# A change to a kernel

A Trainium2 kernel in raw Bass. Each change is traced through the code before it is run; then its result is given, and at the end why.

## The inputs

From the reference program:

~~~python
D_MODEL = 1024
BATCH = 1
SEQ = 256
DEPTH = 2
N_DENSE = (DEPTH + 1) // 2
N_MOE = DEPTH // 2
MLA_HEADS = 8
MLA_NOPE = 64
MLA_ROPE = 32
MLA_QK = MLA_NOPE + MLA_ROPE
MLA_V = 64
MLA_Q_RANK = D_MODEL // 4
MLA_KV_RANK = D_MODEL // 4
ROPE_BASE = 10000.0
Q_BLOCK = 128
GLA_HEADS = 4
GLA_DK = 64
GLA_DV = 128
GLA_GATE_RANK = 16
GLA_TAU = 16.0
GLA_CHUNK = 16
POOL_WINDOWS = (2, 4, 8, 16)
POOL_GROUP = 128
POOL_WIDTH = 4 * POOL_GROUP
N_BRANCH = 3
BRANCH_WIDTH = 512
D_FF = 2816
N_EXPERTS = 8
TOP_K = 2
D_EXPERT = 1408
EPS = 1e-6
IN_SPLITS = (MLA_Q_RANK, MLA_KV_RANK, MLA_ROPE,
             GLA_HEADS * GLA_DK, GLA_HEADS * GLA_DK, GLA_HEADS * GLA_DV, GLA_GATE_RANK, GLA_HEADS * GLA_DV,
             POOL_WIDTH, N_BRANCH * D_MODEL)
D_IN = sum(IN_SPLITS)
kernel_name = 'hybrid_mla_gla_pool_gated_moe'
_drawn_inputs = setup_inputs
def setup_inputs(seed: int = 0) -> dict:
    key = jax.random.key(seed)
    ks = jax.random.split(key, 32)
    f32 = jnp.float32
    def w(k, shape, fan_in):
        return jax.random.normal(k, shape, f32) * fan_in ** -0.5
    def gain(k, shape):
        return 1.0 + 0.05 * jax.random.normal(k, shape, f32)
    x = jax.random.normal(ks[0], (BATCH, SEQ, D_MODEL), f32)
    offset = jax.random.randint(ks[1], (BATCH, 1), 0, 1024, dtype=jnp.int32)
    positions = jnp.arange(SEQ, dtype=jnp.int32)[None, :] + offset
    return {
        'x': x,
        'positions': positions,
        'g_mix': gain(ks[2], (DEPTH, D_MODEL)),
        'w_in': w(ks[3], (DEPTH, D_MODEL, D_IN), D_MODEL),
        'g_cq': gain(ks[4], (DEPTH, MLA_Q_RANK)),
        'w_uq': w(ks[5], (DEPTH, MLA_Q_RANK, MLA_HEADS * MLA_QK), MLA_Q_RANK),
        'g_ckv': gain(ks[6], (DEPTH, MLA_KV_RANK)),
        'w_ukv': w(ks[7], (DEPTH, MLA_KV_RANK, MLA_HEADS * (MLA_NOPE + MLA_V)), MLA_KV_RANK),
        'g_qk_q': gain(ks[8], (DEPTH, MLA_QK)),
        'g_qk_k': gain(ks[9], (DEPTH, MLA_QK)),
        'w_gla_gate_up': w(ks[10], (DEPTH, GLA_GATE_RANK, GLA_HEADS * GLA_DK), GLA_GATE_RANK),
        'b_gla_gate': 0.1 * jax.random.normal(ks[11], (DEPTH, GLA_HEADS * GLA_DK), f32),
        'g_gla_out': gain(ks[12], (DEPTH, GLA_DV)),
        'w_pool': w(ks[13], (DEPTH, len(POOL_WINDOWS), POOL_GROUP, POOL_GROUP), POOL_GROUP),
        'pool_scale': gain(ks[14], (DEPTH, POOL_WIDTH)),
        'w_branch': w(ks[15], (DEPTH, N_BRANCH, BRANCH_WIDTH, D_MODEL), BRANCH_WIDTH),
        'w_out': w(ks[16], (DEPTH, D_MODEL, D_MODEL), D_MODEL),
        'g_ffn': gain(ks[17], (DEPTH, D_MODEL)),
        'w_ffn_gate': w(ks[18], (N_DENSE, D_MODEL, D_FF), D_MODEL),
        'w_ffn_up': w(ks[19], (N_DENSE, D_MODEL, D_FF), D_MODEL),
        'w_ffn_down': w(ks[20], (N_DENSE, D_FF, D_MODEL), D_FF),
        'w_router': w(ks[21], (N_MOE, D_MODEL, N_EXPERTS), D_MODEL),
        'w_exp_gate': w(ks[22], (N_MOE, N_EXPERTS, D_MODEL, D_EXPERT), D_MODEL),
        'w_exp_up': w(ks[23], (N_MOE, N_EXPERTS, D_MODEL, D_EXPERT), D_MODEL),
        'w_exp_down': w(ks[24], (N_MOE, N_EXPERTS, D_EXPERT, D_MODEL), D_EXPERT),
    }
def setup_inputs(seed=0):
    import zlib
    import numpy as np
    out = dict(_drawn_inputs(seed))
    spreads = {}
    factors = {'g_cq': 3.548, 'g_ckv': 2.795, 'g_qk_q': 4.46, 'g_qk_k': 4.525}
    for name, (base, spread) in spreads.items():
        noise = np.random.default_rng([zlib.crc32(name.encode()), seed]).standard_normal(out[name].shape)
        drawn = base * np.exp(spread * noise) if base else spread * noise
        out[name] = __import__('jax').numpy.asarray(drawn.astype(out[name].dtype))
    for name, factor in factors.items():
        out[name] = (out[name] * factor).astype(out[name].dtype)
    return out
~~~

## The kernel

This version passes the check below. Parts that the changes do not touch are left out, as marked.

~~~python
import concourse.bass as bass
from concourse import mybir
from contextlib import ExitStack
import numpy as np
D, T, DEPTH, P = 1024, 256, 2, 128
KD = D // P
TT = T // P
H, NOPE, ROPE, DV = 8, 64, 32, 64
QK = NOPE + ROPE
HALF = ROPE // 2
RANK = D // 4
KR = RANK // P
GH, GDK, GDV, GRANK, GC = 4, 64, 128, 16, 16
TAU = 16.0
LEVELS = 8
WINDOWS = (2, 4, 8, 16)
NG = len(WINDOWS)
NBR, BW = 3, 512
KB = BW // P
DFF, NE, DE = 2816, 8, 1408
# ... lines 21 to 35 left out
UNIT_LOADS = ["G0", "U0", "G1", "U1", "D0", "G2", "U2", "D1", "G3", "U3", "D2", "D3"]
NDENSE = DFF // UF
CAP = 96
# ... lines 39 to 90 left out
    bank, n = AUX[key]
    return bank, AUX_USES[bank] * r + n
SLOT, NSLOT = 3072, 4
# ... lines 94 to 96 left out
PARAMS = [("g_mix", DEPTH * KD), ("g_ffn", DEPTH * KD), ("g_cq", DEPTH * KR), ("g_ckv", DEPTH * KR),
          ("b_gla_gate", DEPTH * 2), ("g_gla_out", DEPTH), ("pool_scale", DEPTH * NG),
          ("g_qk_q", DEPTH), ("g_qk_k", DEPTH)]
PCOL, NPAR = {}, 0
for _n, _k in PARAMS:
    PCOL[_n] = NPAR
    NPAR += _k
LOADS = (["va", "vb", "cq", "ckv", "gq", "gk", "uq", "ukv", "oga", "ogb", "ua", "ub"]
# ... lines 105 to 108 left out
W_IN = {"va": (C_GV, 256), "vb": (C_GV + 256, 272), "cq": (C_Q, 256), "ckv": (C_KV, 288), "gq": (C_GQ, 256), "gk": (C_GK, 256),
# ... lines 110 to 114 left out
SPLIT_NO = {name: i for i, name in enumerate(SPLIT)}
READER = {**{x: x for x in W_IN}, "ckv": "ckv1", "ogb": "og1", "vb": "vb1", **{x: f"b{x[2]}{x[3]}1" for x in BRANCH_LOADS},
          "out2": "w01", "out3": "w11"}
HALF_K = {"oga": 0, "ogb": 1}
# ... lines 119 to 125 stand in the diff
    return [0, 0, mixer, NDENSE * per][segment]
def half_place(j):
    i = j // 2
    half = 0 if UNIT_LOADS[i][0] == "D" else j % 2
    same = [x for x in range(i % NSLOT, len(UNIT_LOADS), NSLOT) if half == 0 or UNIT_LOADS[x][0] != "D"]
    return half, len(same), same.index(i)
NB = 6
QUADS = [f"{a}{hf}" for a in range(TT) for hf in range(2)]
MIX_USES = (["hm00", "hm01", "va", "hm10", "hm11", "vb0", "vb1", "cq", "ckv0", "ckv1", "gq", "lt0", "lt1", "lr", "gk"]
# ... lines 135 to 143 left out
USES = [(L, u) for L in range(DEPTH) for u in MIX_USES]
# ... lines 145 to 147 left out
    for L, name in USES:
# ... lines 149 to 155 left out
def hybrid_trunk(nc, A, out):
# ... lines 157 to 159 left out
    ADD, SUB, MUL, MAX, MIN = ALU.add, ALU.subtract, ALU.mult, ALU.max, ALU.min
    ctx = ExitStack()
    with ctx:
        def sb(name, shape, dt=F32):
            return ctx.enter_context(nc.sbuf_tensor(name, shape, dt))
        def over(*wanted):
            with ExitStack() as tmp:
                return [tmp.enter_context(nc.sbuf_tensor(name, shape, dt)) for name, shape, dt in wanted]
        sems = {}
        def sem(name):
            if name not in sems:
                sems[name] = ctx.enter_context(nc.semaphore(name))
            return sems[name]
        ring = sb("ring", [P, NSLOT, SLOT])
        x_tok = sb("x_tok", [P, TT, D])
        hT, = over(("hT", [P, KD, T], F32))
        hTe, w_hi_last = over(("hTe", [P, TSLOTS, 2, KD, CAP], F32R), ("w_hi_last", [P, 1, SLOT // 2], F32R))
        h_hi = sb("h_hi", [P, KD, T], F32R)
        h_lo = sb("h_lo", [P, KD, T], F32R)
# ... lines 179 to 192 left out
        xn = big[:, 0:TT * D].rearrange("p (a d) -> p a d", a=TT)
        gain = big[:, TT * D:TT * D + D]
# ... lines 195 to 225 left out
        q = qk[0:QK, 0:2048].rearrange("p (h t) -> p h t", h=H)
        k = qk[0:QK, 2048:4096].rearrange("p (h t) -> p h t", h=H)
# ... lines 228 to 231 left out
        rns = sb("rns", [P, 2 * 2 * DEPTH + 2 * DEPTH])
# ... lines 233 to 237 left out
        ident = sb("ident", [P, P])
# ... lines 239 to 243 left out
        grope = sb("grope", [P, 2, DEPTH, ROPE])
        krt = sb("krt", [P, 2, TT, ROPE])
        invf = sb("invf", [P, HALF])
# ... lines 247 to 252 stand in the diff
        sloti = scr[:, PADW:PADW + CAP].bitcast(I32)
        attn = Pr[:, :, :].rearrange("p a j -> p (a j)")[:, 0:4 * T].rearrange("p (c x) -> p c x", c=2)
        attn_far = PT[:, :, :].rearrange("p a j -> p (a j)")[:, 0:2 * T].rearrange("p (c x) -> p c x", c=2)
# ... lines 256 to 263 left out
        def half_inv(L, a):
            x = 4 * DEPTH + 2 * L + a
            return rns[:, x:x + 1]
        def by_row(ap, n):
            return ap.unsqueeze(2).broadcast_to([P, TT, n])
        def every(ap, n):
            return ap.unsqueeze(1).broadcast_to([ap.shape[0], n, T])
# ... lines 271 to 287 left out
        wgu = rows3[0:GRANK, 0:DEPTH, :]
        posi = scr[:, 5 * T:5 * T + TT].bitcast(I32)
        posf = scr[:, 5 * T + TT:5 * T + 2 * TT]
        wr = sb("wr", [P, KD, NE])
# ... lines 292 to 300 left out
        PS = ctx.enter_context(nc.psum_tensor("PS", [P, 8, 512], F32))
# ... lines 302 to 305 left out
        def use(L, name):
            b, n = USE[(L, name)]
            return PS[:, b, :], sem(f"bank_full{b}"), sem(f"bank_free{b}"), n
# ... lines 309 to 315 left out
        def norm_block(w, a, c):
            return 4 * w + (a + 2 * c if w % 2 else 2 * a + c)
# ... lines 318 to 344 left out
        def round_hi(act, u, j, kind, n):
            b, uses = half_buffer(u, j)
            i = j // 2
            half, per, place = half_place(j)
            act.wait_ge(sem(f"half_full{i % NSLOT}{half}"), 16 * (per * n + per * NDENSE * kind + place + 1))
# ... lines 350 to 354 left out
        def rest_lo(dve, u, j):
# ... lines 356 to 359 left out
            dve.tensor_tensor(lo, ring[:, (j // 2) % NSLOT, w0:w0 + words], hi.bitcast(F32), SUB).then_inc(sem(f"lo_ready{b}"), 1)
# ... lines 361 to 377 left out
        def piece_done(eng, L, name, p):
# ... lines 379 to 385 left out
            elif last in GATE_LOADS:
# ... lines 387 to 392 left out
        def piece_of(L, name, p):
            n = PIECE_WORDS[name]
            s, _ = slot_of(L, name)
            return ring[:, s, p * n:(p + 1) * n], m_hi[:, p, 0:n], m_lo[:, p, 0:n]
        block = ctx.enter_context(nc.Block())
# ... lines 398 to 404 stand in the diff
            def mixer_read(L, name):
                if name in SPLIT:
                    sp.wait_ge(sem("m_lo_ready"), piece_no(L, name, PIECES - 1) + 1)
                    return
                _, full, _, n = use(L, LAST_USE[name])
                sp.wait_ge(full, n + 1)
            def unit_read(u, i):
                wait_lo(sp, u, 2 * i + 1)
            def mixer_load(L, name):
                s, _ = slot_of(L, name)
                i = LOADS.index(name)
                if i == NSLOT - 1 and L == 0:
                    sp.wait_ge(use(-1, "par")[1], 1)
                if i >= NSLOT:
                    mixer_read(L, LOADS[i - NSLOT])
                elif L > 0:
                    unit_read(dense_unit(NDENSE - 1), len(UNIT_LOADS) - NSLOT + i)
                def put(src, cols, first=0):
                    kk = src.shape[0] // P
                    dst = ring[:, s, first:first + kk * cols].rearrange("p (k c) -> p k c", k=kk)
                    sp.dma_start(dst, kp(src)).then_inc(sem(f"slot_full{s}"), 16)
# ... lines 426 to 433 stand in the diff
                    kh = HALF_K[name]
                    put(w_in[L, kh * 512:(kh + 1) * 512, c0:c0 + cn], cn)
                elif name in W_IN:
                    c0, cn = W_IN[name]
                    put(w_in[L, :, c0:c0 + cn], cn)
                elif name == "uq":
                    put(w_uq[L], H * QK)
                elif name == "ukv":
                    put(w_ukv[L], H * (NOPE + DV))
                elif name == "pool":
                    dst = ring[:, s, 0:NG * P].rearrange("p (g c) -> p g c", g=NG)
                    sp.dma_start(dst, A["w_pool"][L].rearrange("g p c -> p g c")).then_inc(sem(f"slot_full{s}"), 16)
                elif name[:2] == "br":
                    n, hf = int(name[2]), int(name[3])
                    put(A["w_branch"][L, n, :, hf * 512:(hf + 1) * 512], 512)
                elif name in GATE_LOADS:
                    j, kh = divmod(int(name[1:]), 2)
                    put(w_in[L, kh * 512:(kh + 1) * 512, C_G + j * 512:C_G + (j + 1) * 512], 512)
                else:
                    kh, c = divmod(int(name[3]), 2)
                    put(A["w_out"][L, kh * 512:(kh + 1) * 512, c * 512:(c + 1) * 512], 512)
            def unit_loads(kind, wg, wu, wd, x, uo):
                wg, wu, wd = wg[x], wu[x], wd[x]
                for i, name in enumerate(UNIT_LOADS):
                    s = i % NSLOT
                    g0, gn = GROUPS[int(name[1])]
                    words, _ = half_words(2 * i)
                    if i >= NSLOT:
                        unit_read((kind, uo), i - NSLOT)
                    elif isinstance(uo, int) and uo == 0:
                        mixer_read(kind, LOADS[max(x for x in range(NL) if x % NSLOT == i)])
                    else:
                        unit_read((kind, uo - 1), len(UNIT_LOADS) - NSLOT + i)
                    for half in range(2):
                        dst = ring[:, s, half * words:(half + 1) * words]
                        if name[0] == "D":
                            if half:
                                src = wd[g0 * P:(g0 + gn) * P, :].rearrange("(k p) c -> p k c", p=P)
                                dst = ring[:, s, 0:gn * D].rearrange("p (k c) -> p k c", k=gn)
                                sp.dma_start(dst, src).then_inc(sem(f"half_full{s}0"), 16)
                        else:
                            w = wg if name[0] == "G" else wu
                            rows = slice(half * D // 2, (half + 1) * D // 2)
                            src = w[rows, g0 * P:(g0 + gn) * P].rearrange("(k p) c -> p k c", p=P)
                            sp.dma_start(dst.rearrange("p (k c) -> p k c", k=KD // 2), src).then_inc(sem(f"half_full{s}{half}"), 16)
            for i, name in enumerate(LOADS):
# ... lines 480 to 485 stand in the diff
                          .then_inc(sem("pos_in"), 16)
                    for x, g in enumerate(("g_qk_q", "g_qk_k")):
                        for L in range(DEPTH):
                            sp.dma_start(grope[:, x, L, :], A[g][L:L + 1, NOPE:QK].broadcast_to([P, ROPE]))\
                              .then_inc(sem("grope_in"), 16)
            fg = A["w_ffn_gate"][0].rearrange("k (u c) -> u k c", c=UF)
            fu = A["w_ffn_up"][0].rearrange("k (u c) -> u k c", c=UF)
            fd = A["w_ffn_down"][0].rearrange("(u k) c -> u k c", k=UF)
            unit_loads(0, fg, fu, fd, 0, 0)
            with sp.Fori(1, NDENSE) as i:
# ... lines 496 to 498 left out
            eg, eu, ed = A["w_exp_gate"][0], A["w_exp_up"][0], A["w_exp_down"][0]
            unit_loads(1, eg, eu, ed, 0, 0)
            with sp.Fori(1, NE) as e:
                unit_loads(1, eg, eu, ed, e, e)
            sp.wait_ge(sem("passes_known"), 1)
            npass = sp.value_load(npi[0:1, 0:1], min_val=1, max_val=PASSES)
            with sp.If(npass > 1):
                with sp.Fori(1, npass) as r:
                    with sp.Fori(0, NE) as e:
                        unit_loads(1, eg, eu, ed, e, r * NE + e)
        @block.tensor
        def _(pe):
# ... lines 511 to 519 left out
            def wslot(s, kk, cols):
                return ring[:, s, 0:kk * cols].rearrange("p (k c) -> p k c", k=kk)
# ... lines 522 to 524 left out
            def turn_h(L, which, a, c):
                w = 2 * L + (which == "hf")
                bank, full = begin(L, f"{which}{a}{c}")
                if w == 2 * DEPTH - 1:
# ... lines 529 to 536 stand in the diff
            def spread(w):
                if w == 1:
                    pe.wait_ge(sem("gate_free0"), gate_no(1, 0))
                pe.wait_ge(sem("diag_ready"), w + 1)
                pe.matmul(PS[:, 6, 0:T], ones[:, :], rdiag, start=True, stop=True).then_inc(sem("rnb_full"), 1)
# ... lines 542 to 546 left out
            def by_pieces(L, name, groups, x_hi=h_hi, x_lo=h_lo, k0=0, total=KD, ahead={}, opening={}):
# ... lines 548 to 571 left out
            def token_after_token(L, name, dsts, fulls, x_hi=h_hi, x_lo=h_lo, k0=0, total=KD, between={}, source=None):
                cols = W_IN[name][1] if name in W_IN else 512
                per = PIECE_WORDS[name] // cols
                for a in range(TT):
                    for p in range(PIECES):
# ... lines 577 to 582 left out
                        for k in range(per):
# ... lines 584 to 586 left out
                            t = slice(a * P, (a + 1) * P)
# ... lines 588 to 601 left out
            def zeros(n, b):
                for _ in range(n):
                    pe.matmul(PS[:, b, :], zb[:, :], zb[:, :].unsqueeze(1).broadcast_to([P, 4, P]), start=True, stop=True,
                              skip_group_check=True)
            IDLE_BANK = USE[(-1, "par")][0]
# ... lines 607 to 614 stand in the diff
                if L == 0:
                    turn_h(L, "hm", 0, 0), turn_h(L, "hm", 0, 1)
                    zeros(MORE_ZEROS, IDLE_BANK)
                bank, full = begin(L, "va")
                token_after_token(L, "va", [bank[:, a * 256:(a + 1) * 256] for a in range(TT)], [None, full],
# ... lines 620 to 670 left out
                pe.wait_ge(sem("gu_in"), 16)
# ... lines 672 to 687 left out
                def gate(i, ahead={}):
# ... lines 689 to 691 left out
                    for a in range(TT):
                        groups.append((sem(f"gate_full{a}"), [(PS[:, 6 + a, :], 0, 512, a)]))
# ... lines 694 to 718 left out
                def near(v):
# ... lines 720 to 726 left out
                    for d in range(2):
                        for a in range(1 if v == LEVELS else TT):
                            for c, (bank, full) in enumerate(banks):
                                rows = slice(c * GDK, (c + 1) * GDK)
# ... lines 731 to 738 left out
                                else:
                                    o, half = (2 * d + a) * 64, P if v < LEVELS - 1 else 64
# ... lines 741 to 954 left out
            def first_gather(r, pair, tokens):
                e0, ne = BATCHES[0]
                n = ne * CAP
                for part, rows in enumerate((htok_hi, htok_lo)):
                    done = sem(("htok_hi_ready", "htok_lo_ready")[part])
                    for a in tokens:
                        pe.wait_ge(done, a + 1 if pair < KD // 4 else TT + a + 1)
# ... lines 962 to 968 left out
            def first_gathered(r, pairs):
                pe.wait_ge(sem("first_hi_copied"), KD // 2 * r + pairs)
                pe.wait_ge(sem("first_lo_copied"), KD // 2 * r + pairs)
# ... lines 972 to 1108 left out
        def _(pool):
            step = Chain(pool, sem("pool_step"))
            pool.memset(zb[:], 0.0).then_inc(sem("zeros_ready"), 1)
            pool.memset(ring[:, NSLOT - 1, 0:P], 0.0).then_inc(sem("rows_clear"), 1)
# ... lines 1113 to 1142 left out
            for L in range(DEPTH):
# ... lines 1144 to 1168 left out
                for g, w in enumerate(WINDOWS):
# ... lines 1170 to 1172 left out
                    pool.tensor_tensor(u[:, g, PADW:W], win[:, PADW:W], u[:, g, PADW:W], SUB).then_inc(sem("pooled"), 1)
# ... lines 1174 to 1184 left out
            for a in range(TT):
# ... lines 1186 to 1188 left out
                pool.dma_start(y[:, a, :], x_tok[:, a, :]).then_inc(sem("residual_out"), 16)
# ... lines 1190 to 1213 left out
            for r in range(1, PASSES):
                with pool.If(npass > r):
                    rows_added(r)
# ... lines 1217 to 1231 stand in the diff
                return bank, free
            def freed(L, name):
                _, _, free, n = use(L, name)
                act.wait_ge(free, n + 1)
            def pcol(name, i=0, rows=P):
                return par[0:rows, PCOL[name] + i:PCOL[name] + i + 1]
            def two(ap):
                return ap.rearrange("p (a t) -> p a t", a=2)
# ... lines 1240 to 1246 stand in the diff
                    piece_done(act, L, name, p)
                    raw, hi, _ = piece_of(L, name, p)
                    act.activation(hi, raw, ACT.Copy).then_inc(sem("m_hi_ready"), 1)
            FIRST, LAST = range(PIECES - 1), [PIECES - 1]
            def load_gain(w):
                act.dma_start(gain, A[("g_mix", "g_ffn")[w % 2]][w // 2:w // 2 + 1, :].broadcast_to([P, D])).then_inc(sem("gain_in"), 16)
# ... lines 1253 to 1258 stand in the diff
            def roots(w):
                act.wait_ge(sem("squared"), 2 * w + 2)
                act.activation(inv_rms(w), ssn[:, :], ACT.Sqrt, bias=eps[:, 0:1], scale=1.0 / D).then_inc(sem("rn_ready"), 1)
            def high(w, a, c):
                bank, free = full(w // 2, f"{('hm', 'hf')[w % 2]}{a}{c}")
                x = bank.rearrange("p (k t) -> p k t", t=P)
# ... lines 1265 to 1275 stand in the diff
                act.activation(rnb[:, :], PS[:, 6, 0:T], ACT.Copy).then_inc(sem("rnb_set"), 1)
            def mixer(L):
                w = 2 * L
                if L:
# ... lines 1280 to 1286 stand in the diff
                    bank, free = full(-1, "par")
                    act.activation(par[:, :], bank[:, 0:NPAR], ACT.Copy).then_inc(free, 1)
                    freed(-1, "par")
                    c = PCOL["g_qk_q"]
                    act.activation(par[NOPE:QK, c:c + 2 * DEPTH], ones[NOPE:QK, 0:2 * DEPTH], ACT.Copy).then_inc(sem("gains_ready"), 1)
# ... lines 1292 to 1298 left out
                for a in range(TT):
                    act.activation(latsq[:, a, :], bank[:, a * RANK:(a + 1) * RANK], ACT.Square, scale=inv_rms(w, a),
# ... lines 1301 to 1303 left out
                for a in range(TT):
                    bank, _ = full(L, f"ckv{a}")
                    act.activation(latsq[:, 2 + a, :], bank[:, 0:RANK], ACT.Square, scale=inv_rms(w, a), accum_out=rl[:, 2 + a:3 + a])\
                       .then_inc(sem("latent_squares"), 1)
                act.wait_ge(sem("latent_squares"), 2 * L + 2)
                act.activation(rl[:, :], rl[:, :], ACT.Sqrt, bias=eps[:, 0:1], scale=1.0 / RANK).then_inc(sem("latent_roots"), 1)
                for a in range(TT):
# ... lines 1311 to 1313 left out
                    act.activation(krt[:, 0, a, :], bank[:, RANK:RANK + ROPE], ACT.Copy, scale=inv_rms(w, a)).then_inc(sem("kr_in"), 1)
                act.wait_ge(sem("latent_inverse"), L + 1)
                for a in range(TT):
                    bank, free = full(L, f"ckv{a}")
                    act.activation(latn[:, a, RANK:2 * RANK], bank[:, 0:RANK], ACT.Copy, scale=rl[:, 2 + a:3 + a]).then_inc(free, 1)
# ... lines 1319 to 1336 left out
                def out_gate(i):
# ... lines 1338 to 1340 left out
                    act.activation(th[:, :, :], two(bank), ACT.Tanh, scale=half_inv(L, i)).then_inc(sem("og_tanh"), 1)
# ... lines 1342 to 1354 left out
                act.activation(rk16[:, :], rk16[:, :], ACT.Sqrt, bias=eps[:, 0:1], scale=1.0 / QK).then_inc(sem("qk_roots"), 1)
# ... lines 1356 to 1363 left out
                for x in QUADS:
                    a, hf = int(x[0]), int(x[1])
                    bank, free = full(L, f"tq{x}")
                    act.activation(q[:, 4 * hf:4 * hf + 4, a * P:(a + 1) * P], bank[0:QK, :].rearrange("p (h t) -> p h t", h=4),
                                   ACT.Copy, scale=pcol("g_qk_q", L, QK)).then_inc(free, 1)
                act.wait_ge(sem("z_abs"), L + 1)
                act.activation(ztmp[:, 2:4, :], ztmp[:, 2:4, :], ACT.Exp, scale=-1.0).then_inc(sem("z_step"), 1)
# ... lines 1371 to 1405 left out
                def yt_high(a):
# ... lines 1407 to 1410 left out
                    act.activation(y_parts[1][0][:, :, a * P:(a + 1) * P], bank.rearrange("p (h t) -> p h t", t=P), ACT.Copy,
                                   scale=pcol("g_gla_out", L)).then_inc(sem("yt_hi_ready"), 1)
# ... lines 1413 to 1417 left out
                def exps(h):
                    for a in range(TT):
# ... lines 1420 to 1424 left out
                        ins = act.activation(Pr[:, h % 3, w], Pr[:, h % 3, w], ACT.Exp, bias=nbs[:, h % 2, a:a + 1],
                                             scale=-1.0, accum_out=sums[:, h % 2, a:a + 1])
                    ins.then_inc(sem("exp_done"), 1)
                def turned(h):
# ... lines 1429 to 1432 left out
                    act.activation(PT[:, h % 2, :], bank[:, 0:3 * P], ACT.Copy).then_inc(free, 1)
                def values(i):
                    bank, free = full(L, f"o{i}")
                    act.activation(ys[:, i, :], bank[:, 0:T], ACT.Copy).then_inc(free, 1)
                def pool_out(i):
                    bank, free = full(L, f"pl{i}")
                    for j in range(2):
                        ins = act.activation(ys[:, 2 * KB + 2 * i + j, :], bank[:, j * T:(j + 1) * T], ACT.Copy,
                                             scale=pcol("pool_scale", L * NG + 2 * i + j))
# ... lines 1442 to 1454 left out
                act.activation(rg[:, :, :], rg[:, :, :], ACT.Sqrt, bias=eps[:, 2:3], scale=4.0 / GDV).then_inc(sem("go_roots"), 1)
# ... lines 1456 to 1487 left out
            def dense(u, first=False):
                def gate_up(g):
# ... lines 1490 to 1494 left out
                    act.activation(hid_hi[:, g0:g0 + gn, :], hidf[:, 0:gn, :], ACT.Copy).then_inc(sem("hid_hi_ready"), 1)
# ... lines 1496 to 1515 left out
            def first_tokens(r, pair):
                e0, ne = BATCHES[0]
                act.wait_ge(sem("first_hi_full"), KD // 2 * r + pair + 1)
# ... lines 1519 to 1521 left out
            def rows_out(r, e, n):
# ... lines 1523 to 1532 left out
                act.activation(ye[0:CAP, e % 2, 0:512], PS[0:CAP, 6, :], ACT.Copy, scale=rw[0:CAP, e:e + 1]).then_inc(sem("first_ready"), 1)
            def expert(r, e, n):
                for j in range(HALVES + 1):
                    if j == ESPLIT - 1 and e > 0:
                        rows_out(r, e - 1, n - 1)
                    for what, g in high_after(e, j - ESPLIT):
                        if what == "gu":
# ... lines 1540 to 1545 left out
                            act.activation(sile[:, g % 2, 0:gn * P], PS[0:CAP, 2 * (g % 2), 0:gn * P], ACT.Silu,
                                           scale=rsl[0:CAP, e:e + 1])\
                               .then_inc(sem("sile_ready"), 1)
                        elif what == "tr":
# ... lines 1550 to 1552 left out
                            act.activation(hdT_hi[:, g0:g0 + gn, :], PS[:, 4 + b, 0:gn * CAP].rearrange("p (k c) -> p k c", k=gn),
                                           ACT.Copy).then_inc(sem("hdT_hi_ready"), 1)
# ... lines 1555 to 1558 left out
            def one_pass(r):
# ... lines 1560 to 1562 left out
                if isinstance(r, int):
# ... lines 1564 to 1567 left out
                    act.wait_ge(sem("rn_set"), 2 * DEPTH)
                    act.activation(rsp[:, :, 0], inv_rms(2 * DEPTH - 1), ACT.Copy).then_inc(sem("rsp_ready"), 1)
# ... lines 1570 to 1582 left out
        def _(dve):
# ... lines 1584 to 1630 left out
            def rope_factors():
                dve.wait_ge(sem("rope_tables"), 1)
                dve.wait_ge(sem("grope_in"), 16 * 2 * DEPTH)
                cos, sin = (cs[:, i, :].rearrange("p (a j) -> p a j", a=TT) for i in range(2))
                for L in range(DEPTH):
                    for x in range(2):
                        g = grope[:, x, L, :].rearrange("p (s j) -> p s j", s=2)
                        by_cos, by_sin = (ropes[:, L, x, i, :, :].rearrange("p a (s j) -> p a s j", s=2) for i in range(2))
                        for s in range(2):
                            gs, other = (g[:, i, :].unsqueeze(1).broadcast_to([P, TT, HALF]) for i in (s, 1 - s))
# ... lines 1641 to 1643 left out
            def latent_inverse(L):
# ... lines 1645 to 1647 left out
                dve.tensor_tensor(two_rl, two_rl, inv_rms(2 * L).unsqueeze(1).broadcast_to([P, 2, TT]), MUL)\
# ... lines 1649 to 1654 left out
            def turn_rope(x, tmp, by_cos, by_sin, last):
                for s in range(2):
                    ins = dve.tensor_tensor(tmp[..., s * HALF:(s + 1) * HALF], x[..., (1 - s) * HALF:(2 - s) * HALF],
                                            by_sin[..., s * HALF:(s + 1) * HALF], MUL)
                step(ins)
                step(dve.tensor_tensor(x, x, by_cos, MUL))
# ... lines 1661 to 1674 stand in the diff
                dve.wait_ge(sem("htok_hi_ready"), norm_block(0, 0, 0) + a + 2 * c + 1)
                dve.tensor_tensor(htok_lo[:, a, d], xn[:, a, d], htok_hi[:, a, d].bitcast(F32), SUB).then_inc(sem("htok_lo_ready"), 1)
            def inverse(w):
                dve.wait_ge(sem("rn_ready"), w + 1)
                ins = dve.reciprocal(inv_rms(w), inv_rms(w))
                if w % 2 == 0:
                    step(ins)
                    x = 4 * DEPTH + w
# ... lines 1683 to 1685 left out
            def diagonal(w):
                if w == 0:
                    dve.wait_ge(sem("inv_freq"), HALF)
                for a in range(TT):
                    ins = dve.tensor_scalar(rdiag[:, a * P:(a + 1) * P], ident[:, :], inv_rms(w, a), None, MUL)
                ins.then_inc(sem("diag_ready"), 1)
            def split(L, name, pieces=range(PIECES)):
                for p in pieces:
                    dve.wait_ge(sem("m_hi_ready"), piece_no(L, name, p) + 1)
                    raw, hi, lo = piece_of(L, name, p)
                    dve.tensor_tensor(lo, raw, hi.bitcast(F32), SUB).then_inc(sem("m_lo_ready"), 1)
            FIRST, LAST = range(PIECES - 1), [PIECES - 1]
            def mixer(L):
                w = 2 * L
                if L:
                    split(L, "va")
# ... lines 1702 to 1704 left out
                def x_dense(a, c):
                    x = x_tok[:, a, c * 512:(c + 1) * 512]
                    dve.scalar_tensor_tensor(x, PS[:, 4 + 2 * a + c, :], inv_rms(w - 1, a), x, MUL, ADD).then_inc(sem("x_dense"), 1)
                    dve.wait_ge(sem("x_dense"), 2 * a + c + 1)
# ... lines 1709 to 1722 stand in the diff
                v_half("va", 0)
                split(L, "cq", FIRST)
                for a in range(TT):
# ... lines 1726 to 1765 left out
                turn_rope(qt[:, :, :, NOPE:QK], qtmp, by_cos, by_sin, lambda ins: ins.then_inc(sem("q_turned"), 1))
# ... lines 1767 to 1770 left out
                dve.tensor_tensor(rk16.rearrange("p (a h) -> p a h", a=TT), rk16.rearrange("p (a h) -> p a h", a=TT),
                                  sskr.unsqueeze(2).broadcast_to([P, TT, H]), ADD).then_inc(sem("k_sums"), 1)
# ... lines 1773 to 1821 left out
                if L == 0:
                    dve.wait_ge(sem("gains_ready"), 1)
                    dve.wait_ge(sem("router_in"), 16)
# ... lines 1825 to 1827 left out
                for x in QUADS:
                    a, hf = int(x[0]), int(x[1])
                    bank, free = full(L, f"tk{x}")
                    dve.tensor_scalar(k[:, 4 * hf:4 * hf + 4, a * P:(a + 1) * P], bank[0:QK, :].rearrange("p (h t) -> p h t", h=4),
                                      pcol("g_qk_k", L, QK), None, MUL).then_inc(free, 1)
# ... lines 1833 to 1930 left out
                def yt_low(a):
# ... lines 1932 to 1934 left out
                    dve.scalar_tensor_tensor(lo, bank.rearrange("p (h t) -> p h t", t=P), pcol("g_gla_out", L),
                                             hi.bitcast(F32), MUL, SUB).then_inc(free, 1)
# ... lines 1937 to 1954 left out
                def merged_low(m):
# ... lines 1956 to 1959 left out
                    dve.tensor_tensor(mg_lo[y], bank.rearrange("p (k t) -> p k t", t=P), mg_hi[y].bitcast(F32), SUB).then_inc(free, 1)
# ... lines 1961 to 2020 left out
            def dense(u, first=False):
                def gate_up(g):
# ... lines 2023 to 2025 left out
                    def gate_scaled(t):
# ... lines 2027 to 2030 left out
                        dve.tensor_tensor(sil[:, t, :], PS[:, tile_bank(g0 + t), 0:T], rnb[:, :], MUL).then_inc(sem("gate_scaled"), 1)
# ... lines 2032 to 2080 left out
            def first_tokens(r, pair):
                e0, ne = BATCHES[0]
                dve.wait_ge(sem("first_lo_full"), KD // 2 * r + pair + 1)
# ... lines 2084 to 2105 left out
            def expert(r, e, n):
                for j in range(HALVES + 1):
# ... lines 2108 to 2113 left out
                    for what, g in rest_after(e, j - ESPLIT):
                        if what == "gu":
                            g0, gn = GROUPS[g]
                            dve.wait_ge(sem("sile_ready"), len(GROUPS) * n + g + 1)
                            dve.tensor_tensor(hide[:, g % 2, 0:gn * P], sile[:, g % 2, 0:gn * P],
                                              PS[0:CAP, 2 * (g % 2) + 1, 0:gn * P], MUL).then_inc(sem("hide_ready"), 1)
                        elif what == "tr":
# ... lines 2121 to 2123 left out
                            dve.tensor_tensor(hdT_lo[:, g0:g0 + gn, :],
                                              PS[:, 4 + b, 0:gn * CAP].rearrange("p (k c) -> p k c", k=gn),
                                              hdT_hi[:, g0:g0 + gn, :].bitcast(F32), SUB).then_inc(sem(f"aux_free{b}"), 1)
# ... lines 2127 to 2142 left out
            def most_rows():
                step(dve.tensor_tensor(rsm[:, 0:2], rt8[:, :, 1], rt8[:, :, 0], SUB))
                inverse(2 * DEPTH - 1)
                dve.tensor_tensor(rsm[:, 0:2], rsm[:, 0:2], inv_rms(2 * DEPTH - 1), MUL).then_inc(sem("logit_gap"), 1)
                dve.wait_ge(sem("rsp_ready"), 1)
                dve.tensor_tensor(rsp[:, :, 1], inv_rms(2 * DEPTH - 1), rsp[:, :, 0].bitcast(F32), SUB).then_inc(sem("rsp_ready"), 1)
            def weigh(r):
                free, every_pos = spare[:, 0, :, :], spare[:, 1, :, :]
                if isinstance(r, int):
# ... lines 2152 to 2161 left out
                    dve.tensor_tensor(wsel[:, :, :, 1], wt[:, :, :], wsel[:, :, :, 0].bitcast(F32), SUB).then_inc(sem("wsel_ready"), 1)
# ... lines 2163 to 2179 left out
            def one_pass(r):
# ... lines 2181 to 2194 left out
                dve.tensor_scalar(pos[:, :, :], pos[:, :, :], float(CAP), None, SUB).then_inc(sem("pos_step"), 1)
# ... lines 2196 to 2207 left out
        self.eng, self.sem, self.n = eng, sem, 0
# ... lines 2209 to 2232 left out
~~~

## The check

Each version is built for the chip and then run in the instruction-level simulator with its race detector on. The run must end, and the outputs must be finite and agree with the reference within bounds. A version can fail by a data race, a semaphore race, a deadlock, NaN or inf, wrong values, a read of memory that it has not written, or a refusal by the build. The simulator fills memory that was never written with NaN and refuses most reads of bytes that still belong to an earlier tile. The race detector takes semaphore waits and drains, with what follows from them, as order. Queue order serves between TensorE's matmuls and transposes, except in the row-tile case below; on another engine it does not order a compute instruction's write after an earlier compute instruction's read, whatever the distance. It also counts as data races, when nothing orders them, two engines on one PSUM bank and 32-partition quadrant, reads included; two matmuls from different row tiles of one tiling mode into one bank and quadrant; and two Pool instructions in which different Q7 cores both read or both write the same 16 partitions, the cores being counted from each operand's start partition. A wait on an engine's compute instruction covers its earlier compute instructions. Most reads of SBUF or PSUM bytes last written under another tensor's name are refused, padding included.

## Change 1, to the kernel above

~~~diff
--- before.py
+++ after.py
@@ -119,7 +119,7 @@
 PIECE_WORDS = {x: KD // (2 if x in HALF_K else 1) // PIECES * W_IN[x][1] if x in W_IN else 512 for x in SPLIT}
 OPEN = ["oga"] + [f"g{i}" for i in range(0, 12, 2)] + ["out0", "out1"]
 USED = [PIECES if x in OPEN else PIECES - 1 for x in SPLIT]
-FIRST_ZEROS, MORE_ZEROS = 13, 5
+FIRST_ZEROS, MORE_ZEROS = 7, 4
 assert len(UNIT_LOADS) % NSLOT == 0
 def filled(segment, s):
     mixer, per = len(range(s, NL, NSLOT)), len(UNIT_LOADS) // NSLOT
@@ -247,6 +247,7 @@
         cs = sb("cs", [P, 2, TT * HALF])
         lrt = cs[:, 0, :].rearrange("p (a r) -> p a r", a=TT)
         par = sb("par", [P, NPAR])
+        gfirst = sb("gfirst", [P, KD])
         eps = sb("eps", [P, 3])
         ang = scr[:, T:T + 4 * TT * HALF].rearrange("p (a t) -> p a t", a=4)
         cnt = scr[:, 0:PADW].bitcast(I32)
@@ -398,7 +399,7 @@
         @block.sync
         def _(sp):
             x_rows = A["x"].rearrange("b (a p) d -> p (b a) d", p=P)
-            sp.dma_start(x_tok[:, 0, :], x_rows[:, 0, :]).then_inc(sem("x_in0"), 16)
+            sp.dma_start(x_tok[:, 0, 0:512], x_rows[:, 0, 0:512]).then_inc(sem("x_in0"), 16)
             w_in, w_uq, w_ukv = A["w_in"], A["w_uq"], A["w_ukv"]
             def kp(ap):
                 return ap.rearrange("(k p) c -> p k c", p=P)
@@ -426,8 +427,11 @@
                 if name == "va" and L == 0:
                     c0, cn = W_IN[name]
                     half = KD // 2 * cn
-                    sp.dma_start(ring[:, s, 0:half].rearrange("p (k c) -> p k c", k=KD // 2), kp(w_in[L, 0:D // 2, c0:c0 + cn]))\
-                      .then_inc(sem("va_first"), 16)
+                    for p in range(2):
+                        sp.dma_start(ring[:, s, p * half // 2:(p + 1) * half // 2].rearrange("p (k c) -> p k c", k=KD // 4),
+                                     kp(w_in[L, p * D // 4:(p + 1) * D // 4, c0:c0 + cn])).then_inc(sem(f"va_piece{p}"), 16)
+                        if p == 0:
+                            sp.dma_start(x_tok[:, 0, 512:D], x_rows[:, 0, 512:D]).then_inc(sem("x_in2"), 16)
                     put(w_in[L, D // 2:D, c0:c0 + cn], cn, half)
                 elif name in HALF_K:
                     c0, cn = W_IN[name]
@@ -480,6 +484,15 @@
                 mixer_load(0, name)
                 if i == 0:
                     sp.dma_start(x_tok[:, 1, :], x_rows[:, 1, :]).then_inc(sem("x_in1"), 16)
+                if i == 1:
+                    sp.wait_ge(sem("rows_clear"), 1)
+                    for pname, n in PARAMS[1:]:
+                        r0 = PCOL[pname]
+                        wide = QK if pname in ("g_qk_q", "g_qk_k") else P
+                        src = A[pname] if wide == QK else A[pname].rearrange("l (k p) -> (l k) p", p=P)
+                        sp.dma_start(ring[r0:r0 + n, NSLOT - 1, 0:wide], src).then_inc(sem("params_in"), 16)
+                    sp.dma_start(wgu[:, :, :], A["w_gla_gate_up"].rearrange("l r c -> r l c")).then_inc(sem("gu_in"), 16)
+                    sp.dma_start(wr[:, :, :], A["w_router"][0].rearrange("(k p) e -> p k e", p=P)).then_inc(sem("router_in"), 16)
                 if i == 2:
                     for a in range(TT):
                         sp.dma_start(posi[:, a:a + 1], A["positions"][:, a * P:(a + 1) * P].rearrange("b p -> p b"))\
@@ -529,8 +542,12 @@
                     evacuated(L, f"w{c}{a}")
                     rows = x_tok
                 else:
-                    pe.wait_ge(sem("xn_ready"), norm_block(w, a, c) + 1)
-                    rows = xn
+                    if w:
+                        pe.wait_ge(sem("xn_ready"), norm_block(w, a, c) - 3)
+                        rows = xn
+                    else:
+                        pe.wait_ge(sem("x_in1" if a else f"x_in{2 * c}"), 16)
+                        rows = x_tok
                 for i in range(4):
                     mm = pe.transpose(bank[:, i * P:(i + 1) * P], rows[:, a, (4 * c + i) * P:(4 * c + i + 1) * P], ident[:, :])
                 mm.then_inc(full, 1)
@@ -607,8 +624,10 @@
             pe.wait_ge(sem("zeros_ready"), 1)
             zeros(FIRST_ZEROS, IDLE_BANK)
             pe.wait_ge(sem("ident_ready"), 1)
+            pe.wait_ge(sem("first_gain_in"), 16)
+            pe.transpose(PS[:, 6, 0:KD], ring[0:KD, NSLOT - 1, 0:P], ident[0:KD, 0:KD]).then_inc(sem("first_gain_full"), 1)
             def parameters():
-                pe.wait_ge(sem("params_in"), 16 * len(PARAMS))
+                pe.wait_ge(sem("params_in"), 16 * (len(PARAMS) - 1))
                 bank, full = begin(-1, "par")
                 pe.transpose(bank[:, 0:NPAR], ring[0:NPAR, NSLOT - 1, 0:P], ident[0:NPAR, 0:NPAR]).then_inc(full, 1)
             def mixer(L):
@@ -1217,15 +1236,10 @@
         @block.scalar
         def _(act):
             rows = ring[:, NSLOT - 1, 0:P]
-            act.dma_start(gain, A["g_mix"][0:1, :].broadcast_to([P, D])).then_inc(sem("gain_in"), 16)
             act.wait_ge(sem("rows_clear"), 1)
-            for name, n in PARAMS:
-                r0 = PCOL[name]
-                wide = QK if name in ("g_qk_q", "g_qk_k") else P
-                src = A[name] if wide == QK else A[name].rearrange("l (k p) -> (l k) p", p=P)
-                act.dma_start(rows[r0:r0 + n, 0:wide], src).then_inc(sem("params_in"), 16)
-            act.dma_start(wgu[:, :, :], A["w_gla_gate_up"].rearrange("l r c -> r l c")).then_inc(sem("gu_in"), 16)
-            act.dma_start(wr[:, :, :], A["w_router"][0].rearrange("(k p) e -> p k e", p=P)).then_inc(sem("router_in"), 16)
+            act.dma_start(rows[0:DEPTH * KD, :], A["g_mix"].rearrange("l (k p) -> (l k) p", p=P)).then_inc(sem("first_gain_in"), 16)
+            act.wait_ge(sem("first_gain_full"), 1)
+            act.activation(gfirst[:, :], PS[:, 6, 0:KD], ACT.Copy).then_inc(sem("first_gain"), 1)
             def full(L, name):
                 bank, f, free, n = use(L, name)
                 act.wait_ge(f, n + 1)
@@ -1240,7 +1254,7 @@
             def split(L, name, pieces=range(PIECES)):
                 s, r = slot_of(L, name)
                 if (L, name) == (0, "va") and max(pieces) < PIECES // 2:
-                    act.wait_ge(sem("va_first"), 16)
+                    act.wait_ge(sem(f"va_piece{max(pieces)}"), 16)
                 else:
                     act.wait_ge(sem(f"slot_full{s}"), 16 * r)
                 for p in pieces:
@@ -1253,6 +1267,8 @@
             def squared(w, a):
                 if w == 0:
                     act.wait_ge(sem(f"x_in{a}"), 16)
+                    if a == 0:
+                        act.wait_ge(sem("x_in2"), 16)
                 if a:
                     act.wait_ge(sem("squared"), 2 * w + 1)
                 act.activation(squares, x_tok[:, a, :], ACT.Square, accum_out=ssn[:, a:a + 1]).then_inc(sem("squared"), 1)
@@ -1265,11 +1281,16 @@
                 k = slice(4 * c, 4 * c + 4)
                 if w == 2 * DEPTH - 1:
                     act.activation(hT[:, k, a * P:(a + 1) * P], x, ACT.Copy).then_inc(free, 1)
+                elif w == 0:
+                    for i in range(4):
+                        ins = act.activation(h_hi[:, 4 * c + i, a * P:(a + 1) * P], x[:, i, :], ACT.Copy,
+                                             scale=gfirst[:, 4 * c + i:4 * c + i + 1])
+                    ins.then_inc(sem("h_hi_ready"), 1)
                 else:
                     act.activation(h_hi[:, k, a * P:(a + 1) * P], x, ACT.Copy).then_inc(sem("h_hi_ready"), 1)
             def token_high(a, c):
                 d = slice(c * 512, (c + 1) * 512)
-                act.wait_ge(sem("xn_ready"), norm_block(2 * DEPTH - 1, a, c) + 1)
+                act.wait_ge(sem("xn_ready"), norm_block(2 * DEPTH - 1, a, c) - 3)
                 act.activation(htok_hi[:, a, d], xn[:, a, d], ACT.Copy).then_inc(sem("htok_hi_ready"), 1)
             def spread(w):
                 act.wait_ge(sem("rnb_full"), w + 1)
@@ -1280,7 +1301,8 @@
                     split(L, "va")
                     high(w, 0, 0), high(w, 0, 1)
                 else:
-                    high(w, 0, 0), split(L, "va", [0]), high(w, 0, 1), split(L, "va", [1]), split(L, "va", [2, 3])
+                    act.wait_ge(sem("first_gain"), 1)
+                    split(L, "va", [0]), high(w, 0, 0), split(L, "va", [1]), high(w, 0, 1), split(L, "va", [2, 3])
                 high(w, 1, 0), high(w, 1, 1)
                 split(L, "vb")
                 if L == 0:
@@ -1661,14 +1683,19 @@
                 last(dve.tensor_tensor(x, x, tmp, ADD))
             def gained(w, a, c):
                 d = slice(c * 512, (c + 1) * 512)
-                dve.wait_ge(sem("gain_in"), 16 * (w + 1))
-                if w == 0:
-                    dve.wait_ge(sem(f"x_in{a}"), 16)
+                dve.wait_ge(sem("gain_in"), 16 * w)
                 dve.tensor_tensor(xn[:, a, d], x_tok[:, a, d], gain[:, d], MUL).then_inc(sem("xn_ready"), 1)
             def low(w, a, c):
                 bank, free = full(w // 2, f"{('hm', 'hf')[w % 2]}{a}{c}")
                 y = (slice(None), slice(4 * c, 4 * c + 4), slice(a * P, (a + 1) * P))
                 dve.wait_ge(sem("h_hi_ready"), norm_block(w, a, c) + 1)
+                if w == 0:
+                    for k in range(4 * c, 4 * c + 4):
+                        t = slice(a * P, (a + 1) * P)
+                        ins = dve.scalar_tensor_tensor(h_lo[:, k, t], bank[:, (k - 4 * c) * P:(k - 4 * c + 1) * P], gfirst[:, k:k + 1],
+                                                       h_hi[:, k, t].bitcast(F32), MUL, SUB)
+                    ins.then_inc(free, 1)
+                    return
                 dve.tensor_tensor(h_lo[y], bank.rearrange("p (k t) -> p k t", t=P), h_hi[y].bitcast(F32), SUB).then_inc(free, 1)
             def token_low(a, c):
                 d = slice(c * 512, (c + 1) * 512)
@@ -1709,14 +1736,14 @@
                 if L:
                     dve.wait_ge(sem("down_full"), 1)
                     x_dense(0, 0), x_dense(0, 1)
-                gained(w, 0, 0), gained(w, 0, 1)
                 if L:
+                    gained(w, 0, 0), gained(w, 0, 1)
                     low(w, 0, 0), low(w, 0, 1)
                     wait_used(dve, dense_unit(NDENSE - 1), HALVES - 1)
                     x_dense(1, 0), gained(w, 1, 0), x_dense(1, 1), gained(w, 1, 1)
                 else:
-                    low(w, 0, 0), split(L, "va", [0]), low(w, 0, 1), split(L, "va", [1, 2])
-                    gained(w, 1, 0), split(L, "va", [3]), gained(w, 1, 1)
+                    dve.wait_ge(sem("first_gain"), 1)
+                    split(L, "va", [0]), low(w, 0, 0), split(L, "va", [1]), low(w, 0, 1), split(L, "va", [2, 3])
                 low(w, 1, 0), low(w, 1, 1)
                 split(L, "vb")
                 inverse(w), diagonal(w)
~~~

### Trace

1. The hunks in order.
 - FIRST_ZEROS and MORE_ZEROS shrink.
 - New SBUF `gfirst` [P, KD].
 - The x rows of a=0 load in two DMAs, `x_in0` and `x_in2`.
 - The first half of `va` loads in two DMAs, `va_piece0` and `va_piece1`, replacing `va_first`.
 - SP takes over the parameter, `wgu` and `wr` DMAs at i == 1, without g_mix.
 - `turn_h` at w=0 transposes `x_tok`. Other xn waits fall by 4.
 - PE transposes g_mix rows into PSUM bank 6. `params_in` counts one DMA fewer.
 - ACT loads g_mix and copies bank 6 to `gfirst`. The gain DMA for w=0 goes.
 - `split`, `squared`, `high`, `token_high`, `gained`, `low` and the L=0 order on ACT and DVE change.

2. Zeros: both constants appear in the printed lines only as counts of warm-up matmuls into `IDLE_BANK`. With 7 and 4, the later `par` transpose still overwrites that bank with its own start, in TensorE queue order. `gfirst` costs 32 bytes of data per partition.

3. Who writes slot 3 before PE reads it? Pool: `pool.memset(ring[:, NSLOT - 1, 0:P], 0.0).then_inc(sem("rows_clear"), 1)`. ACT waits on it, then loads `rows[0:DEPTH * KD, :]`, partitions 0 to 15, with `first_gain_in` +16. SP waits on it too and writes partitions from `PCOL["g_ffn"]` = 16 up to 57 (NPAR = 16+16+4+4+4+2+8+2+2 = 58). The ranges are disjoint, and the PE read of partitions 0:8 touches none that SP writes. The 96-wide g_qk rows keep zeros from the memset in the other 32 columns.

4. `parameters()` waits for 16 * 8 = 128. PARAMS has 9 entries, and `PARAMS[1:]` posts 8 increments of 16, so only the full count passes. It also reads rows 0 to 15. Is that ACT DMA ordered? PE earlier ran `pe.wait_ge(sem("first_gain_in"), 16)`, which covers it. The ckv load into slot 3 still waits on the `par` full semaphore, and PE's first transpose is earlier than that one. Both reads are covered.

5. Values in `gfirst`: row k of "(l k) p" for k below 8 is g_mix[0, 128k+p]. The transpose of [8,128] with an 8x8 identity gives PS[p, 6, k] = g_mix[0, 128k+p]. `ident_ready` is waited on two lines earlier. ACT waits `first_gain_full`, then copies. Scaling partition p of transposed block k by `gfirst[p,k]` equals the old product x*gain, transposed.

6. Bank 6: could a later PE write meet the ACT read? The printed early writer is `spread(0)`, behind `diag_ready` 1. That follows from DVE's `inverse(0)`, behind `rn_ready` 1, which ACT posts in `roots(0)`, after its own copy of bank 6. A wait on an engine's compute instruction covers its earlier compute instructions. Mixer matmuls in any bank need `h_hi_ready`, which ACT also posts after that copy. No collision of the kind the Trainium skill's PSUM page describes can form here on the printed lines.

7. Readers of `gfirst`: ACT waits `first_gain` 1 in mixer(0) before `high`, which closes the same-engine read after write. DVE waits the same before `low`. ACT's wait is needed here: the check takes waits and drains, with what follows from them, as order, and without this wait only queue order stands between the copy and the scale reads.

8. Operands: ACT.Copy with a [P,1] scale is the form of `krt`. `scalar_tensor_tensor` with a PSUM in0, an SBUF scalar and an SBUF in1 takes only one PSUM tensor, which the PSUM page permits. Starts are all partition 0, so the SBUF inputs share a quadrant.

9. Counts in `high` and `low` at w=0: each block (a,c) runs four instructions and increments once, on the last. `h_hi_ready` goes 1,2,3,4 for 00, 01, 10, 11, matching `norm_block(0,a,c)+1` = 1,2,3,4. `low` issues four DVE instructions and increments `free` once. It begins after ACT's read of that bank is done, so the two readers of one bank are ordered. The early `return` skips the old subtraction.

10. x_tok waits: turn 00 reads columns 0:512 behind `x_in0`; turn 01 reads 512:1024 behind `x_in2`; a=1 reads behind `x_in1`. `squared(0,0)` waits `x_in0` and `x_in2`. DVE loses its direct x_in waits, but `low` waits the bank full semaphores that PE posts after them. A later DVE write of x_tok therefore follows the load.

11. xn_ready loses w=0's four increments. For w=1, block 0: 4 - 3 = 1; for w=2, block 3: 8 + 3 - 3 = 8; for w=3, a=1, c=1: 12 + 3 - 3 = 12, the total of three norms. `turn_h` for w=3 takes `x_tok`. gain_in: w=1 now waits 16, the first `load_gain`; w=3 waits 48, the third. Is the load for w=1 now racing an old reader of gain? `gained(0)` no longer exists, so no reader is left. Callers of `load_gain` are left out.

12. `va` pieces: PIECE_WORDS is 8/4*256 = 512. half = 1024, so piece 0 fills words 0:512 from rows 0:256 and piece 1 fills 512:1024 from rows 256:512. `split([0])` waits `va_piece0`; `split([1])` waits `va_piece1`; [2,3] takes `slot_full0`, whose single increment for the rest is unchanged. DVE reads raw after `m_hi_ready`, so it inherits those waits.

13. Could the new order hang? SP issues x, va piece 0, x half, va piece 1, va rest, x a=1, vb, then waits only on Pool's memset, an early instruction, and puts out the parameters before the ckv wait on `par`. PE needs zeros, ident and ACT's DMA, then the x halves. ACT needs PE's transpose, then va piece 0, the bank of 00, piece 1, the bank of 01, pieces 2 and 3, then 10 and 11. DVE runs split 0, low 00, split 1, low 01, split 2 and 3, in ACT's order of production. PE's turns no longer wait on DVE's `gained`, which removes an edge. Each wait has a producer that is earlier or independent.

14. `wgu` and `wr` move to SP with the same destinations and semaphores, 16 each; `pe.wait_ge(sem("gu_in"), 16)` still holds. Semaphore names rise by five net; their total is not printed.

15. Weighing: the riskiest new access is ACT's read of bank 6 before `spread(0)` writes it, closed by `rn_ready` through `diag_ready`. The other exposure is an unprinted wait on `xn_ready` or `va_first`; every printed one is adjusted. The forecast is a run that ends with matching values.

Verdict before the run: it passes the check (chance of passing: 88 in 100).

### Result

The version passed the check. It also gave the right result on a Trainium2 chip.

## Why change 1 passed

A near version failed with a semaphore race:

~~~text
SemaphoreRace: PE (I-577) waits for semaphore $100 x_in0 >= 16, which can be met by SP (I-52) (incremented it to 16) and also by SP (I-54) (incremented it to 32): on hardware the wait may pass after either.
~~~

From that version to this one:

~~~diff
--- before.py
+++ after.py
@@ -432,5 +432,5 @@
                                      kp(w_in[L, p * D // 4:(p + 1) * D // 4, c0:c0 + cn])).then_inc(sem(f"va_piece{p}"), 16)
                         if p == 0:
-                            sp.dma_start(x_tok[:, 0, 512:D], x_rows[:, 0, 512:D]).then_inc(sem("x_in0"), 16)
+                            sp.dma_start(x_tok[:, 0, 512:D], x_rows[:, 0, 512:D]).then_inc(sem("x_in2"), 16)
                     put(w_in[L, D // 2:D, c0:c0 + cn], cn, half)
                 elif name in HALF_K:
@@ -486,4 +486,5 @@
                     sp.dma_start(x_tok[:, 1, :], x_rows[:, 1, :]).then_inc(sem("x_in1"), 16)
                 if i == 1:
+                    sp.wait_ge(sem("rows_clear"), 1)
                     for pname, n in PARAMS[1:]:
                         r0 = PCOL[pname]
@@ -546,5 +547,5 @@
                         rows = xn
                     else:
-                        pe.wait_ge(sem(f"x_in{a}"), 16 if a else 16 * (c + 1))
+                        pe.wait_ge(sem("x_in1" if a else f"x_in{2 * c}"), 16)
                         rows = x_tok
                 for i in range(4):
@@ -1266,5 +1267,7 @@
             def squared(w, a):
                 if w == 0:
-                    act.wait_ge(sem(f"x_in{a}"), 16 if a else 32)
+                    act.wait_ge(sem(f"x_in{a}"), 16)
+                    if a == 0:
+                        act.wait_ge(sem("x_in2"), 16)
                 if a:
                     act.wait_ge(sem("squared"), 2 * w + 1)
~~~

Splitting the first x row block into two DMAs most easily breaks at the wait for the first half. The version sends columns 0:512 on `x_in0` and 512:D on `x_in2`, and PE waits with `pe.wait_ge(sem("x_in1" if a else f"x_in{2 * c}"), 16)`. Each semaphore then has one DMA and one full value, 16. `squared(0, 0)` reads all of row block 0 and waits for both.

In the near version the second half also incremented `x_in0`, PE waited for `16 * (c + 1)` and ACT for 32. The message names that: PE (I-577) waits for `x_in0 >= 16`, which SP (I-52) brings to 16 and SP (I-54) to 32. I-577 is likely the c == 0 turn and I-54 the 512:D DMA.

The deciding rule is the message's: a wait must not be satisfiable by an increment that it does not count and that is ordered neither after the wait nor after the increments that it counts. The Trainium skill's DMA page gives the hardware reason. A DMA's increment of 16 arrives from up to 16 engines separately, so with two DMAs in flight the later one's completions can fill the count before the earlier has landed. The difference also adds `sp.wait_ge(sem("rows_clear"), 1)`, which orders the parameter DMAs after Pool's memset. The near version lacked it too, and the message shown names only `x_in0`; no run shown lacks that wait alone.

The trace in hindsight. The forecast was right. Step 10 decided it by pairing each turn with `x_in0`, `x_in2` or `x_in1`, though it never said that each has a single increment, which is what the near version broke. Step 3 closed the `rows_clear` order.

Step 6 is false in "Mixer matmuls in any bank need `h_hi_ready`": `zeros(MORE_ZEROS, IDLE_BANK)` issues matmuls in mixer(0) with no such wait, into the `par` bank, and the printed lines of the w = 0 turns before it show none either. The rest of that claim rests on left-out matmul lines; the `spread(0)` chain is printed. Recounted and right: `NPAR` 58, `params_in` 128, xn waits 1, 8 and 12, `gain_in` 16 and 48, five more semaphore names.

The pass settles the doubts over unprinted waits and callers of `load_gain`.

To carry over. When one DMA load is split in two so that a consumer can start on the first part, check that each part has its own semaphore, or that the second part's increment is ordered after the first part's or after every wait for the first part alone, and that every reader of the whole is ordered after both, by its own waits or through an engine that has waited.
